# A change to a kernel

A Trainium2 kernel in raw Bass. Each change is traced through the code before it is run; then its result is given, and at the end why.

## The inputs

From the reference program:

~~~python
D_MODEL = 1024
BATCH = 1
SEQ = 256
DEPTH = 2
DEC_BATCH = 8
DEC_SEQ = 8
PAST_LEN = 2048
PAGE_SIZE = 128
MIX_WIDTH = D_MODEL
SGU_HEADS = 4
SGU_WIDTH = MIX_WIDTH // 2
SGU_HEAD_DIM = SGU_WIDTH // SGU_HEADS
CHUNK = 128
POOL_WINDOWS = (2, 4, 8, 16)
POOL_GROUPS = len(POOL_WINDOWS)
POOL_WIDTH = MIX_WIDTH - SGU_WIDTH
POOL_GROUP_DIM = POOL_WIDTH // POOL_GROUPS
POOL_BUF = max(POOL_WINDOWS) - 1
IN_WIDTH = 2 * SGU_WIDTH + POOL_WIDTH
D_FF = 7 * D_MODEL // 2
N_EXPERTS = 8
TOP_K = 2
N_DENSE = (DEPTH + 1) // 2
N_MOE = DEPTH // 2
EPS = 1e-6
kernel_name = 'hybrid_sgu_pool_adaln_decoder_step'
_drawn_inputs = setup_inputs
def setup_inputs(seed: int = 0) -> dict:
    key = jax.random.key(seed)
    ks = jax.random.split(key, 32)
    f32 = jnp.float32
    nrm = lambda k, shape, s: jax.random.normal(k, shape, f32) * s
    gain = lambda k, shape: 1.0 + nrm(k, shape, 0.02)
    return {
        'x_prompt': nrm(ks[0], (BATCH, SEQ, D_MODEL), 1.0),
        'x_sample': nrm(ks[1], (DEC_BATCH, DEC_SEQ, D_MODEL), 1.0),
        'state_pool': nrm(ks[2], (DEPTH, DEC_BATCH, POOL_BUF, POOL_WIDTH), 1.0),
        'c_prompt': nrm(ks[3], (BATCH, D_MODEL), 1.0),
        'c_sample': nrm(ks[4], (DEC_BATCH, D_MODEL), 1.0),
        'norm1_g': gain(ks[5], (DEPTH, D_MODEL)),
        'norm2_g': gain(ks[6], (DEPTH, D_MODEL)),
        'ada_w': nrm(ks[7], (DEPTH, D_MODEL, 6 * D_MODEL), 0.5 * D_MODEL ** -0.5),
        'ada_b': nrm(ks[8], (DEPTH, 6 * D_MODEL), 0.02),
        'w_in': nrm(ks[9], (DEPTH, D_MODEL, IN_WIDTH), D_MODEL ** -0.5),
        'v_norm_g': gain(ks[10], (DEPTH, SGU_WIDTH)),
        'v_norm_b': nrm(ks[11], (DEPTH, SGU_WIDTH), 0.02),
        'sgu_w': nrm(ks[12], (DEPTH, SGU_HEADS, CHUNK, CHUNK), CHUNK ** -0.5),
        'sgu_b': 1.0 + nrm(ks[13], (DEPTH, SGU_HEADS, CHUNK), 0.1),
        'pool_w': nrm(ks[14], (DEPTH, POOL_GROUPS, POOL_GROUP_DIM, POOL_GROUP_DIM), POOL_GROUP_DIM ** -0.5),
        'pool_scale': 1.0 + nrm(ks[15], (DEPTH, POOL_WIDTH), 0.1),
        'branch_a_g': gain(ks[16], (DEPTH, SGU_WIDTH)),
        'branch_b_g': gain(ks[17], (DEPTH, POOL_WIDTH)),
        'w_out': nrm(ks[18], (DEPTH, MIX_WIDTH, D_MODEL), MIX_WIDTH ** -0.5),
        'ffn_w1': nrm(ks[19], (N_DENSE, D_MODEL, D_FF), D_MODEL ** -0.5),
        'ffn_w3': nrm(ks[20], (N_DENSE, D_MODEL, D_FF), D_MODEL ** -0.5),
        'ffn_w2': nrm(ks[21], (N_DENSE, D_FF, D_MODEL), D_FF ** -0.5),
        'router_w': nrm(ks[22], (N_MOE, D_MODEL, N_EXPERTS), D_MODEL ** -0.5),
        'moe_w1': nrm(ks[23], (N_MOE, N_EXPERTS, D_MODEL, D_FF), D_MODEL ** -0.5),
        'moe_w3': nrm(ks[24], (N_MOE, N_EXPERTS, D_MODEL, D_FF), D_MODEL ** -0.5),
        'moe_w2': nrm(ks[25], (N_MOE, N_EXPERTS, D_FF, D_MODEL), D_FF ** -0.5),
        'final_g': gain(ks[26], (D_MODEL,)),
    }
def setup_inputs(seed=0):
    import zlib
    import numpy as np
    out = dict(_drawn_inputs(seed))
    spreads = {}
    factors = {'norm2_g': 3.449,
     'v_norm_g': 2.907,
     'v_norm_b': 2.82,
     'branch_a_g': 6.145,
     'branch_b_g': 6.316,
     'final_g': 2.777}
    for name, (base, spread) in spreads.items():
        noise = np.random.default_rng([zlib.crc32(name.encode()), seed]).standard_normal(out[name].shape)
        drawn = base * np.exp(spread * noise) if base else spread * noise
        out[name] = __import__('jax').numpy.asarray(drawn.astype(out[name].dtype))
    for name, factor in factors.items():
        out[name] = (out[name] * factor).astype(out[name].dtype)
    return out
~~~

## The kernel

This version passes the check below. Parts that the changes do not touch are left out, as marked.

~~~python
from contextlib import ExitStack
import numpy as np
import concourse.bass as bass
import concourse.mybir as mybir
F32 = mybir.dt.float32
F32R = mybir.dt.float32r
I32 = mybir.dt.int32
U32 = mybir.dt.uint32
ALU = mybir.AluOpType
ACT = mybir.ActivationFunctionType
AX = mybir.AxisListType
P = 128
D = 1024
KD = D // P
DEPTH = 2
NP_TOK = 256
NSEQ = 8
TS = 8
NS_TOK = NSEQ * TS
T = NP_TOK + NS_TOK
VBLK = (0, P, T - P)
BLK = [P, P, NS_TOK]
NBLK = len(BLK)
ROWS = 1 + NSEQ
NMOD = 6 * KD
QROWS = 32
H = 4
# ... lines 28 to 34 stand in the diff
KB = B // P
NSTEP = DFF // B
E = 8
EPS = 1e-6
NV = 84
R_N1, R_N2, R_ADAB, R_PS, R_AG, R_BG, R_FG = 0, 8, 16, 64, 68, 72, 76
RAW = 6
SPL = 3
EXTRA_MAX = 4
NI = E + EXTRA_MAX
AHEAD = 2
PAD = 4
N_IN, N_OUT, N_FFN = 6, 4, 6 * NSTEP
GROUP_COLS = 4 * B
GROUPS = [(0, 0, 4), (0, 0, 4), (0, 1, 8), (0, 2, 8), (1, 0, 8), (1, 1, 8), (1, 2, 8)]
GROUP_AT = [sum(n for _, _, n in GROUPS[:g]) for g in range(len(GROUPS) + 1)]
FIRST_A, FIRST_B = 0, 1
SELF_A, SELF_B = [2, 5], [3, 6]
NEXT = 4
def mixer_parts(l):
    n_ada = 2 * (N_IN if l == 0 else N_IN - 1)
    parts = []
    for j in range(N_IN):
        parts += [("in", l, 1), ("ada", 2 if 2 * j < n_ada else 0)]
    if l == 0:
        parts[1], parts[2] = parts[2], parts[1]
    more = 2 if l == 0 else 0
    parts += [("out", l, 1), ("ada", more), ("out", l, 1), ("ada", more), ("out", l, 2)]
# ... lines 63 to 72 left out
START, START_S = {}, {}
# ... lines 74 to 89 left out
S_OUT = [START_S["out", l] for l in range(DEPTH)]
S_FFN = START_S["ffn", 0]
U_FFN = U_OF_SPLIT[S_FFN + 2] - 2
def build_program(nc):
    shapes = {
        'x_prompt': (1, NP_TOK, D), 'x_sample': (NSEQ, TS, D), 'state_pool': (DEPTH, NSEQ, BUF, HALF),
        'c_prompt': (1, D), 'c_sample': (NSEQ, D), 'norm1_g': (DEPTH, D), 'norm2_g': (DEPTH, D),
        'ada_w': (DEPTH, D, 6 * D), 'ada_b': (DEPTH, 6 * D), 'w_in': (DEPTH, D, 3 * HALF),
        'v_norm_g': (DEPTH, HALF), 'v_norm_b': (DEPTH, HALF), 'sgu_w': (DEPTH, H, P, P), 'sgu_b': (DEPTH, H, P),
# ... lines 99 to 103 left out
    out_shapes = [(1, NP_TOK, D), (NSEQ, TS, D), (DEPTH, 1, BUF, HALF), (DEPTH, NSEQ, BUF, HALF),
                  (DEPTH, 1, P, HALF), (DEPTH, NSEQ, TS, HALF)]
# ... lines 106 to 113 left out
def write_program(nc, ctx, d, o):
    def sb(name, shape, dt=F32):
        return ctx.enter_context(nc.sbuf_tensor(name, shape, dt))
# ... lines 117 to 141 left out
        return out
    (h_hi, h_lo, g_hi, g_lo), (xs_hi, xs_lo, gt_hi, gt_lo, gt2_hi, gt2_lo, slot_sel, scale_row, shift_row) = views(
        "split", F32R,
        [(KD, T), (KD, T), (KB, T), (KB, T)],
        [(KD, P), (KD, P), (KB, P), (KB, P), (KB, P), (KB, P), (D,), (D,), (D,)])
    scale_row, shift_row = scale_row.bitcast(F32), shift_row.bitcast(F32)
    slot_row = scale_row[:, 0:NBLK * P]
    ey_hi, ey_lo = (v.rearrange("p k c -> p (k c)") for v in (xs_hi, xs_lo))
    x = sb("x", [P, KD, T])
    hf = sb("hf", [P, KD, T])
    sq = hf
    yb = hf[:, H:KD, :]
    rstd = sb("rstd", [P, T])
    stdt = rstd
    mod = sb("mod", [P, DEPTH, NMOD, ROWS])
    gain = sb("gain", [P, DEPTH, 2, KD, ROWS])
    modrow = sb("modrow", [P, B])
    cT = sb("cT", [P, KD, QROWS])
    ident = sb("ident", [P, P])
    ones = sb("ones", [P, P])
    below = sb("below", [P, P])
    iota = sb("iota", [P, P])
    eps = sb("eps", [P, 1])
    (vng, vnb, pw, gw, gs), (x_tok,) = views(
        "mix", F32, [(HALF,), (HALF,), (H, P), (DEPTH, H, P), (DEPTH, H, NS_TOK)], [(NBLK, D)])
    pp = sb("pp", [P, H, PADP + NP_TOK])
    sp_ = sb("sp_", [P, DEPTH, H, NSEQ, BUF + TS])
# ... lines 169 to 175 stand in the diff
    smp = sb("smp", [P, 2, NS_TOK])
    rw = sb("rw", [P, KD, E])
    logit = sb("logit", [P, NBLK, E])
    top = sb("top", [P, NBLK, 8])
    topi = sb("topi", [P, NBLK, 8], U32)
    topf = sb("topf", [P, NBLK, 8])
    pos = sb("pos", [P, 2, NBLK])
    gate = sb("gate", [P, 2, NBLK])
    dtop = sb("dtop", [P, NBLK])
    etop = sb("etop", [P, NBLK])
    pidx = sb("pidx", [P, 1])
    eoff = sb("eoff", [P, E])
    tab = sb("tab", [P, EXTRA_MAX + 1])
    inj = sb("inj", [P, EXTRA_MAX, E])
    inj2 = sb("inj2", [P, EXTRA_MAX, E])
    table = sb("table", [P, EXTRA_MAX + 2], I32)
    idx_now = sb("idx_now", [P, 1], U32)
    rwg = sb("rwg", [P, KD, E])
    s_rows = sb("s_rows", [P, E])
    s_sel = sb("s_sel", [P, NS_TOK])
    s_tok = sb("s_tok", [P, 2, E])
    tok_ss = sb("tok_ss", [P, 2, NBLK])
    tok_sb = sb("tok_sb", [P, NBLK])
    tok_sd = sb("tok_sd", [P, NBLK])
    tok_rs = sb("tok_rs", [P, NBLK])
    own0 = sb("own0", [P, NBLK])
    run0 = sb("run0", [P, PAD + E])
# ... lines 203 to 210 left out
    ((x_sq, xtok, gw_raw, gs_raw, buf_raw), (uT, v_gelu, v_norm, wa, wb, wsa, wsb), (facc, zero_rows, _, silu_t),
     (htok, xs_tok, e_silu, e_g, e_y, gt2s, oh, chosen, over1, posn, tmpe, own, later_by,
      thr, tokid, at_least, item_id, item_no, slot_no,
      idx_f, posi_f, dsum, y_ss, y_sd, y_rs, later, sooner, place, part, y_gate)) = views(
        "plain", F32,
        [(H * T,), (NBLK, D), (DEPTH * H, P), (DEPTH * H, P), (DEPTH, HALF)],
        [(H, T), (NBLK, HALF), (NBLK, HALF), (H, PADP + NP_TOK), (H, PADP + NP_TOK),
         (H, NSEQ, BUF + TS), (H, NSEQ, BUF + TS)],
# ... lines 219 to 226 left out
    hrow = hf[:].rearrange("p a b -> p (a b)")
# ... lines 228 to 232 left out
    xs_scaled = hf[:, :, NP_TOK:T]
    mrow = gt2s[:, 0:3 * P].rearrange("p (j c) -> p j c", c=P)
    scale_s, shift_s = e_y[0:NS_TOK], pp[:].rearrange("p a b -> p (a b)")[0:NS_TOK, 0:D]
# ... lines 236 to 242 left out
    vrow = pst[0:NV, 0:DEPTH * P].rearrange("p (a b) -> p a b", b=P)
    NEWROWS = NS_TOK + BUF
    sps = hrow[:, 0:H * NEWROWS].rearrange("p (h t) -> p h t", t=NEWROWS)
    iota_i = rstd[:, 0:P].bitcast(I32)
    ps = ctx.enter_context(nc.psum_tensor("ps", [P, 8, 512], F32))
# ... lines 248 to 271 left out
    mod_add = sem("mod_add")
# ... lines 273 to 291 left out
    gate_mm = sem("gate_mm")
    ya_done = sem("ya_done")
# ... lines 294 to 365 left out
    layer_in = sem("layer_in")
# ... lines 367 to 380 left out
    def _(sp):
# ... lines 382 to 400 left out
        def load_out(l, j):
            load(U_OF_SPLIT[S_OUT[l] + j], wblock(d['w_out'][l], *OUT_ORDER[j]))
        def load_mixer(l):
            for j in range(N_IN):
# ... lines 405 to 408 left out
                elif 1 <= j < N_IN - 1:
                    load_ada(SELF_B[l], 2 * j - 2, 2 * j)
            for j in range(N_OUT):
                load_out(l, j)
                if l == 0 and j < 2:
                    load_ada(SELF_B[l], 2 * j + 4, 2 * j + 6)
# ... lines 415 to 418 left out
        sp.dma_start(xtok[0:NS_TOK, 2, :], d['x_sample'].rearrange("b t d -> (b t) d")).then_inc(x_in, 16)
# ... lines 420 to 447 left out
        for j, (wide, narrow) in enumerate(((scale_row, scale_s), (shift_row, shift_s), (gt2p, gt2s[0:NS_TOK]))):
            by_row = d['mod_rows'][j].rearrange("(k r) c -> r k c", r=ROWS)
            sp.dma_start(wide.rearrange("p (k c) -> p k c", c=P), by_row[0].partition_broadcast(P)).then_inc(rows_in, 16)
            for b in range(NSEQ):
                sp.dma_start(narrow[b * TS:(b + 1) * TS].rearrange("p (k c) -> p k c", c=P),
                             by_row[1 + b].partition_broadcast(TS)).then_inc(rows_in, 16)
# ... lines 454 to 464 left out
                    put(4 - 6 + j, src, s)
            for j, src in enumerate(step_units(*w, NSTEP)):
                put(4 + 6 * (NSTEP - 1) + j, src)
        sp.wait_ge(plain_used, n_plain)
        with sp.Fori(0, E) as e:
            load_item(e, e)
        sp.wait_ge(routed, 1)
        n_items = sp.value_load(table[0:1, EXTRA_MAX:EXTRA_MAX + 1], min_val=E, max_val=E + EXTRA_MAX)
        with sp.If(n_items > E):
            with sp.Fori(E, n_items) as i:
                ex = sp.value_load(table[0:1, bass.ds(i - E, 1)], min_val=0, max_val=E - 1)
                load_item(i, ex)
            sp.nop()
        for b in range(NBLK):
            n = BLK[b]
            sp.wait_ge(y_done, b + 1)
            dst = o[0][0, b * P:(b + 1) * P, :] if b < 2 else o[1].rearrange("b t d -> (b t) d")
            sp.dma_start(dst, y1[b][0:n]).then_inc(y_stored, 16)
        sp.wait_ge(y_stored, 16 * NBLK)
        sp.wait_ge(stored, 16 * DEPTH * 3)
        sp.wait_ge(v_stored, 16 * DEPTH * 2)
    @block.gpsimd
    def _(gp):
        steps = [0]
        def step(ins):
            steps[0] += 1
            ins.then_inc(pool_step, 1)
# ... lines 492 to 498 stand in the diff
        g.memset(cT[:], 0.0).then_inc(c_zero, 1)
        step(g.memset(ident[:], 0.0))
        step(g.affine_select(out=ident[:], in_=ident[:], compare_op=ALU.not_equal, fill=1.0, base=0,
                             pattern=[[-1, P]], channel_multiplier=1))
        g.memset(ones[:], 1.0)
        step(g.memset(eps[:], EPS))
        g.nop().then_inc(const, 1)
        g.affine_select(out=below[:], in_=ones[:], compare_op=ALU.is_gt, fill=0.0, base=0,
                        pattern=[[1, P]], channel_multiplier=-1)
        step(g.iota(iota_i[:], pattern=[[1, P]], base=0, channel_multiplier=0))
        step(g.tensor_copy(iota[:], iota_i[:]))
        step(g.iota(idx_now[:].bitcast(I32), pattern=[[1, 1]], base=0, channel_multiplier=1))
        step(g.tensor_copy(pidx[:], idx_now[:].bitcast(I32)))
        g.memset(pp[:, :, 0:PADP], 0.0)
        g.memset(tok_ss[:], 1.0)
        g.memset(tok_sd[:], 1.0)
        g.memset(upto[:], 0.0)
        g.memset(run0[:], 0.0)
        g.memset(run1[:], 0.0)
        g.memset(run2[:], 0.0)
        g.memset(logit[:], 0.0).then_inc(zeroed, 1)
        g.memset(idx_now[:], 0).then_inc(y_free, 1)
        step(g.memset(gs_raw, 0.0))
        for b in range(NSEQ):
            for l in range(DEPTH):
                gp.dma_start(gs_raw[b * TS:(b + 1) * TS, l * H:(l + 1) * H, NS_TOK + b * TS:NS_TOK + (b + 1) * TS],
                             d['sgu_w'][l, :, 0:TS, 0:TS].rearrange("h t s -> t h s")).then_inc(aux_in, 16)
        gp.wait_ge(row_out, 1)
        gp.dma_start(buf_raw[0:NSEQ * BUF], d['state_pool'].rearrange("l b r c -> (b r) l c")).then_inc(aux_in, 16)
        load_layer(0)
        for l in range(DEPTH):
            gp.dma_start(o[3][l, :, 0:BUF - TS, :], d['state_pool'][l, :, TS:BUF, :]).then_inc(stored, 16)
        gp.wait_ge(prep_cp, 6)
        step(g.affine_select(out=gw[:], in_=gw[:], compare_op=ALU.is_ge, fill=0.0, base=0,
                             pattern=[[0, DEPTH * H], [1, P]], channel_multiplier=-1))
        g.affine_select(out=gs[:], in_=gs[:], compare_op=ALU.is_ge, fill=0.0, base=P - NS_TOK,
                        pattern=[[0, DEPTH * H], [1, NS_TOK]], channel_multiplier=-1).then_inc(masked, 1)
        for l in range(DEPTH):
            gp.wait_ge(p_out, 2 * (l + 1))
            ssrc = sp_[:, l]
            for j, w in enumerate(WIN):
                sdst, half = (wsb if j % 2 else wsa), w // 2
                ins = g.tensor_tensor(sdst[:, j:, :, w - 1:], ssrc[:, j:, :, w - 1:],
                                      ssrc[:, j:, :, w - 1 - half:BUF + TS - half], ALU.add)
                if j < 3:
                    step(ins)
                ssrc = sdst
            ins.then_inc(win_s, 1)
            gp.wait_ge(v_done, l + 1)
            gp.dma_start(o[4][l, 0], v_norm[:, 1, :]).then_inc(v_stored, 16)
            gp.dma_start(o[5][l].rearrange("b t c -> (b t) c"), v_norm[NS_TOK:P, 2, :]).then_inc(v_stored, 16)
            gp.wait_ge(st_cp, l + 1)
# ... lines 551 to 557 stand in the diff
                gp.wait_ge(v_stored, 32 * (l + 1))
                step(g.memset(zero_rows, 0.0))
                for e in range(E - 1, NI):
                    gp.dma_start(d['item_rows'][e * P:(e + 1) * P, :], zero_rows).then_inc(zero_out, 16)
        for k in range(0, KD, 2):
            gp.wait_ge(x_new, 2 * KD // 2 + k // 2 + 1)
            g.tensor_tensor(xs_scaled[:, k:k + 2, :].rearrange("p k (b t) -> p k b t", t=TS),
                            x[:, k:k + 2, NP_TOK:T].rearrange("p k (b t) -> p k b t", t=TS),
                            gain[:, 1, 1, k:k + 2, 1:ROWS].unsqueeze(3).to_broadcast([P, 2, NSEQ, TS]),
                            ALU.mult).then_inc(xs_scale, 1)
        for b in range(NBLK):
            n = BLK[b]
            gp.wait_ge(tok_cp, b + 1)
            gp.dma_start(d['tok_rows'][b * P:b * P + n, :], htok[0:n, b, :]).then_inc(tok_out, 16)
        gp.dma_start(fgain, d['final_g'].partition_broadcast(P)).then_inc(fg_in, 16)
        def fetch():
            gp.indirect_dma_start(xs_tok, None, d['tok_rows'],
                                  bass.IndirectOffsetOnAxis(ap=idx_now[:, 0:1], axis=0)).then_inc(gath, 16)
        gp.wait_ge(idx_ready, 1)
        gp.wait_ge(tok_out, 16 * NBLK)
        fetch()
        gp.wait_ge(counted, 1)
        n_items = gp.value_load(table[0:1, EXTRA_MAX:EXTRA_MAX + 1], min_val=E, max_val=NI)
        gp.wait_ge(xs_tr, 2)
        gp.wait_ge(idx_ready, 2)
        step(g.tensor_copy(idx_now[:], idx[:, 1:2]))
        fetch()
        with gp.Fori(0, n_items - 1) as i:
# ... lines 586 to 604 left out
        gp.dma_start(slot_row, d['slot_rows'].rearrange("p b -> (p b)").partition_broadcast(P)).then_inc(slots_in, 16)
# ... lines 606 to 611 left out
    def _(act):
# ... lines 613 to 644 left out
        def first_std():
# ... lines 646 to 655 left out
            a.activation(v_std[0:NS_TOK, 2:3], v_mv[0:NS_TOK, 2, 0:1], ACT.Sqrt, scale=1.0 / D,
                         bias=eps[0:NS_TOK]).then_inc(std_ready, 1)
# ... lines 658 to 668 left out
        def norm_affine(l, which):
            n = 2 * l + which
            for b in range(KD // 2):
                act.wait_ge(scaled, 4 * n + b + 1)
                for k in (2 * b, 2 * b + 1):
                    a.activation(hf[:, k, 0:NP_TOK], hf[:, k, 0:NP_TOK], ACT.Identity,
# ... lines 675 to 677 left out
                a.activation(h_hi[:, 2 * b:2 * b + 2, 0:T], hf[:, 2 * b:2 * b + 2, :], ACT.Copy).then_inc(hhi, 1)
        def first_affine(b0):
            for b in range(b0, b0 + 2):
                act.wait_ge(scaled, b + 1)
                for k in (2 * b, 2 * b + 1):
                    a.activation(hf[:, k, 0:NP_TOK], hf[:, k, 0:NP_TOK], ACT.Identity,
                                 scale=gain[:, 0, 0, k, 0:1], bias=mod[:, 0, k, 0:1]).then_inc(affine, 1)
                act.wait_ge(affine, 2 * b + 2)
                a.activation(h_hi[:, 2 * b:2 * b + 2, 0:T], hf[:, 2 * b:2 * b + 2, :], ACT.Copy).then_inc(hhi, 1)
        def mix_hi(l, k0, n_mix):
            for k in range(0, H, 2):
                act.wait_ge(mixed, n_mix + k // 2 + 1)
                a.activation(h_hi[:, k0 + k:k0 + k + 2, 0:T], hf[:, k0 + k:k0 + k + 2, :], ACT.Copy).then_inc(mixed_hi, 1)
# ... lines 691 to 694 left out
        def project_in(l):
# ... lines 696 to 701 left out
            a.activation(pp[:, :, PADP:], ps[:, 0:H, 0:NP_TOK], ACT.Copy).then_inc(p_out, 1)
            for gi in range(H):
                a.activation(sp_[:, l, gi, :, BUF:], ps[:, gi, NP_TOK:T].rearrange("p (b t) -> p b t", t=TS),
                             ACT.Copy)
            a.activation(sps[:, :, 0:NS_TOK], ps[:, 0:H, NP_TOK:T], ACT.Copy)
            a.activation(sps[:, :, NS_TOK:], ps[:, 0:H, NP_TOK - BUF:NP_TOK], ACT.Copy).then_inc(p_out, 1)
# ... lines 708 to 719 left out
            a.activation(pst[0:NEWROWS], ps[0:NEWROWS, 1, :], ACT.Copy).then_inc(st_cp, 1)
# ... lines 721 to 725 left out
            for k in range(0, H, 2):
                a.activation(uT[:, k:k + 2, :], yb[:, k:k + 2, :], ACT.Square).then_inc(sq_ready, 1)
            act.wait_ge(v_var, l + 1)
            a.activation(v_std[:], v_mv[:, :, 1], ACT.Sqrt, bias=eps[:]).then_inc(v_sd, 1)
            if l:
                ada_rows(SELF_B[1])
            std(4 * l + 1, 4, HALF)
            a.activation(etop[:, 0:1], eps[:], ACT.Gelu_apprx_tanh)
            hi_to(S_OUT[l] + 1)
        def mixer(l):
            act.wait_ge(split_used, S_IN[l] + N_IN)
            a.activation(uT[:], ps[:, 0:H, 0:T], ACT.Gelu_apprx_tanh).then_inc(u_out, 1)
# ... lines 738 to 743 left out
            hi_to(S_OUT[l] + 2)
            if l == 0:
                ada_rows(SELF_B[0])
            hi_to(S_OUT[l] + 3)
            act.wait_ge(ya_done, l + 1)
            for k in range(0, H, 2):
                a.activation(sq[:, k:k + 2, :], uT[:, k:k + 2, :], ACT.Square).then_inc(sq_ready, 1)
            std(4 * l + 2, 0, HALF)
            mix_hi(l, 0, 4 * l + 2)
            hi_to(S_OUT[l] + N_OUT)
# ... lines 754 to 823 left out
        a.activation(s_tok[0:NS_TOK, 1, :], ps[0:NS_TOK, 7, E:2 * E], ACT.Copy).then_inc(s_cp, 1)
# ... lines 825 to 898 left out
    def _(ve):
# ... lines 900 to 902 left out
        def step(ins):
            steps[0] += 1
            ins.then_inc(dve, 1)
            ve.wait_ge(dve, steps[0])
# ... lines 907 to 915 left out
        def lo_to(s):
            while cur[0] < s:
                lo(cur[0])
                cur[0] += 1
# ... lines 920 to 933 left out
        step(v.reciprocal(v_rstd[0:NS_TOK, 2:3], v_std[0:NS_TOK, 2:3]))
# ... lines 935 to 940 left out
        def weights_in(l):
            ve.wait_ge(prep_tr, 11 + 2 * l)
            ins = v.tensor_copy(gw[:, l], ps[:, 4, :].rearrange("p (h t) -> p h t", t=P))
            if l == 0:
                ins = v.tensor_copy(gs[:], ps[:, 5, :].rearrange("p (l h t) -> p l h t", l=DEPTH, t=NS_TOK))
            ins.then_inc(prep_cp, 1)
            ve.wait_ge(prep_tr, 12 + 2 * l)
            v.tensor_copy(sp_[:, l, :, :, 0:BUF],
                          ps[:, 6, 0:H * NSEQ * BUF].rearrange("p (g b r) -> p g b r", g=H, r=BUF)).then_inc(prep_cp, 1)
        def ada_add(g):
            ve.wait_ge(row_tr, g + 1)
            l, part, _ = GROUPS[g]
            chunks = slice(2 * KD * part, 2 * KD * (part + 1))
            biases = vec[:, l, R_ADAB + 2 * KD * part:R_ADAB + 2 * KD * (part + 1)]
            if g > FIRST_B:
                rows = ps[:, TURN_BANK[g], :].rearrange("p (m j r) -> p j m r", m=4, j=4)[:, :, :, 0:ROWS]
                v.tensor_tensor(mod[:, l, chunks, :].rearrange("p (j m) r -> p j m r", m=4), rows,
                                biases.rearrange("p (j m) -> p j m", m=4).unsqueeze(3).to_broadcast([P, 4, 4, ROWS]),
# ... lines 959 to 963 left out
            step(v.tensor_tensor(out, rows[:, 0, :, :, 0:ROWS], bias.unsqueeze(3).to_broadcast([P, 2, 4, ROWS]), ALU.add))
            v.tensor_tensor(out, out, rows[:, 1, :, :, 0:ROWS], ALU.add).then_inc(mod_add, 1)
        def first_gain(half):
            ve.wait_ge(mod_add, half + 1)
            k = 4 * half
            step(v.scalar_tensor_tensor(out=gain[:, 0, 0, k:k + 4], in0=mod[:, 0, KD + k:KD + k + 4, :], scalar=1.0,
                                        in1=vec[:, 0, R_N1 + k:R_N1 + k + 4].unsqueeze(2).to_broadcast([P, 4, ROWS]),
                                        op0=ALU.add, op1=ALU.mult))
        def ada_gain(l, which):
            ve.wait_ge(mod_add, (SELF_B[l] if which else NEXT) + 1)
            r = (R_N1, R_N2)[which]
            c = (3 * which + 1) * KD
            step(v.scalar_tensor_tensor(out=gain[:, l, which], in0=mod[:, l, c:c + KD, :], scalar=1.0,
                                        in1=vec[:, l, r:r + KD].unsqueeze(2).to_broadcast([P, KD, ROWS]),
# ... lines 978 to 981 left out
        def norm_scale(k):
            step(v.tensor_tensor(hf[:, k:k + 2, :], x[:, k:k + 2, :],
                                 rstd[:].unsqueeze(1).to_broadcast([P, 2, T]), ALU.mult))
        def norm(l, which):
# ... lines 986 to 988 left out
            def scale_pair(b):
# ... lines 990 to 992 left out
                smp_v = hf[:, k:k + 2, NP_TOK:T].rearrange("p k (b t) -> p k b t", t=TS)
                gn = gain[:, l, which, k:k + 2, 1:ROWS].unsqueeze(3).to_broadcast([P, 2, NSEQ, TS])
                sh = mod[:, l, 3 * KD * which + k:3 * KD * which + k + 2, 1:ROWS].unsqueeze(3).to_broadcast(
                    [P, 2, NSEQ, TS])
                step(v.tensor_tensor(smp_v, smp_v, gn, ALU.mult))
                v.tensor_tensor(smp_v, smp_v, sh, ALU.add).then_inc(scaled, 1)
            def lo_pair(b):
# ... lines 1000 to 1002 left out
                v.tensor_tensor(h_lo[:, k:k + 2, 0:T], hf[:, k:k + 2, :], h_hi[:, k:k + 2, 0:T].bitcast(F32),
                                ALU.subtract).then_inc(h_ready, 1)
            if n == 0:
                for half in range(2):
                    ada_add(half)
                    first_gain(half)
                    scale_pair(2 * half)
                    scale_pair(2 * half + 1)
                    lo_to(S_IN[l] + 1 + half)
                    lo_pair(2 * half)
                    lo_pair(2 * half + 1)
                return
            scale_pair(0)
            scale_pair(1)
            lo_pair(0)
            scale_pair(2)
            lo_pair(1)
            scale_pair(3)
            lo_pair(2)
            lo_pair(3)
        def project_in(l):
            s = S_IN[l]
            if l == 0:
                lo_to(s + 2)
                weights_in(0)
            if l:
                lo_to(s + 2)
                ada_add(SELF_A[1])
# ... lines 1031 to 1037 stand in the diff
            if l:
                ve.wait_ge(v_stored, 32 * l)
            for j in range(NBLK * H):
                ins = v.bn_stats(v_stat[:, j, :], v_gelu[:, j // H, (j % H) * P:(j % H + 1) * P])
            step(ins)
            for j in range(NBLK * H):
                ins = v.bn_aggr(v_mv[:, j, :], v_stat[:, j, :])
            ins.then_inc(v_var, 1)
            lo_to(s + 6)
            ve.wait_ge(v_sd, l + 1)
            ve.wait_ge(layer_in, 64 * (l + 1))
            ve.wait_ge(v_var, l + 1)
            step(v.reciprocal(v_rstd[:], v_std[:]))
            for j in range(NBLK * H):
                cols = slice((j % H) * P, (j % H + 1) * P)
                ins = v.tensor_scalar(v_norm[:, j // H, cols], v_gelu[:, j // H, cols], v_mv[:, j, 0:1],
                                      v_rstd[:, j:j + 1], ALU.subtract, ALU.mult)
            step(ins)
            step(v.tensor_tensor(v_norm[:], v_norm[:], vng[:].unsqueeze(1).to_broadcast([P, NBLK, HALF]),
                                 ALU.mult))
            v.tensor_tensor(v_norm[:], v_norm[:], vnb[:].unsqueeze(1).to_broadcast([P, NBLK, HALF]),
                            ALU.add).then_inc(v_done, 1)
            if l == 0:
                ada_add(SELF_A[0])
            branch_scale(l, 4 * l + 2, yb, H, R_BG)
        def pooled(l):
            ve.wait_ge(p_out, 2 * (l + 1))
            n, src = PADP + NP_TOK, pp
# ... lines 1066 to 1076 left out
                                       in1=sp_[:, l, j, :, BUF:], op0=ALU.mult, op1=ALU.subtract)
                ins = v.tensor_tensor(first[:, j, :], ws[:, j, PADP:2 * PADP], rcnt[:, j, :], ALU.mult)
            step(ins)
            for j in range(H):
                dj = wb if j % 2 == 0 else wa
                ins = v.tensor_tensor(dj[:, j, PADP:2 * PADP], first[:, j, :], pp[:, j, PADP:2 * PADP], ALU.subtract)
            ins.then_inc(d_done, 1)
        def branch_scale(l, n_std, src, k0, row):
            ve.wait_ge(std_ready, n_std)
            step(v.reciprocal(rstd[:], stdt[:]))
            for k in range(H):
                ins = v.scalar_tensor_tensor(out=hf[:, k0 + k, :], in0=src[:, k, :],
                                             scalar=vec[:, l, row + k:row + k + 1], in1=rstd[:],
                                             op0=ALU.mult, op1=ALU.mult)
                if k % 2:
                    ins.then_inc(mixed, 1)
        def branch_lo(k0, n_mix):
            for k in range(0, H, 2):
                ve.wait_ge(mixed_hi, n_mix + k // 2 + 1)
                v.tensor_tensor(h_lo[:, k0 + k:k0 + k + 2, 0:T], hf[:, k0 + k:k0 + k + 2, :],
                                h_hi[:, k0 + k:k0 + k + 2, 0:T].bitcast(F32), ALU.subtract).then_inc(h_ready, 1)
        def mixer(l):
            if l:
                ada_add(SELF_B[1])
                ada_gain(l, 1)
                ve.wait_ge(rw_in, 16)
                v.tensor_tensor(rwg[:], rw[:], gain[:, 1, 1, :, 0:1].to_broadcast([P, KD, E]),
# ... lines 1104 to 1112 stand in the diff
            branch_scale(l, 4 * l + 3, uT, 0, R_AG)
            branch_lo(0, 4 * l + 2)
        pairs = [0]
        def residual_part(l, mod_chunk, k, src):
            gt = mod[:, l, mod_chunk + k:mod_chunk + k + 2, :]
            for q in range(2):
                v.scalar_tensor_tensor(out=x[:, k + q, 0:NP_TOK], in0=src[:, q, 0:NP_TOK], scalar=gt[:, q, 0:1],
                                       in1=x[:, k + q, 0:NP_TOK], op0=ALU.mult, op1=ALU.add)
            step(v.tensor_tensor(smp[:].rearrange("p k (b t) -> p k b t", t=TS),
                                 src[:, :, NP_TOK:T].rearrange("p k (b t) -> p k b t", t=TS),
                                 gt[:, :, 1:ROWS].unsqueeze(3).to_broadcast([P, 2, NSEQ, TS]), ALU.mult))
            step(v.tensor_tensor(x[:, k:k + 2, NP_TOK:T], x[:, k:k + 2, NP_TOK:T], smp[:], ALU.add))
        def residual(l, mod_chunk, k, src):
            gt = mod[:, l, mod_chunk + k:mod_chunk + k + 2, :]
            for q in range(2):
                v.scalar_tensor_tensor(out=x[:, k + q, 0:NP_TOK], in0=src[:, q, 0:NP_TOK], scalar=gt[:, q, 0:1],
                                       in1=x[:, k + q, 0:NP_TOK], op0=ALU.mult, op1=ALU.add)
            if pairs[0]:
                ve.wait_ge(x_new, pairs[0])
            step(v.tensor_tensor(smp[:].rearrange("p k (b t) -> p k b t", t=TS),
                                 src[:, :, NP_TOK:T].rearrange("p k (b t) -> p k b t", t=TS),
                                 gt[:, :, 1:ROWS].unsqueeze(3).to_broadcast([P, 2, NSEQ, TS]), ALU.mult))
            v.tensor_tensor(x[:, k:k + 2, NP_TOK:T], x[:, k:k + 2, NP_TOK:T], smp[:], ALU.add).then_inc(x_new, 1)
            pairs[0] += 1
        def project_out(l):
            s = S_OUT[l]
            lo_to(s + 4)
            for c in range(2):
                if l == 0:
                    lo_to(S_FFN + 1 + c)
# ... lines 1143 to 1151 left out
        for k in range(0, KD, 2):
            step(v.tensor_tensor(hf[:, k:k + 2, :], x[:, k:k + 2, :],
                                 ps[:, 0, 0:T].unsqueeze(1).to_broadcast([P, 2, T]), ALU.mult))
# ... lines 1155 to 1174 left out
        lo_to(s0 + 3)
        ada_add(NEXT)
        ada_gain(1, 0)
        lo_to(s0 + 6)
# ... lines 1179 to 1191 left out
        lo_to(cur[0] + 4)
        ffn_mul(s1 + 34, 7)
        lo_to(cur[0] + 1)
        ffn_lo(7, h_hi, h_lo)
        ffn_add(0, s1 + 35, 12)
        lo_to(cur[0] + 1)
# ... lines 1198 to 1210 left out
        lo_to(S_IN[1] + 1)
# ... lines 1212 to 1218 left out
        v.tensor_tensor(tokid[:], tokid[:], pidx[:, 0:1].unsqueeze(1).to_broadcast([P, 2, NBLK]), ALU.add)
# ... lines 1220 to 1222 left out
        v.tensor_copy(s_sel[0:ROWS].rearrange("p (b t) -> p b t", t=TS),
                      ident[0:ROWS, 1:ROWS].unsqueeze(2).to_broadcast([ROWS, NSEQ, TS]))
# ... lines 1225 to 1230 left out
        ve.wait_ge(rows_in, 16 * 3 * (1 + NSEQ))
        ve.wait_ge(v_stored, 32 * DEPTH)
        for half in range(2):
            cols = slice(half * HALF, (half + 1) * HALF)
# ... lines 1235 to 1259 left out
        for j in range(2):
            ins = v.tensor_tensor(oh[:, j], iota[:, 0:E].unsqueeze(1).to_broadcast([P, NBLK, E]),
                                  topf[:, :, j].unsqueeze(2).to_broadcast([P, NBLK, E]), ALU.is_equal)
# ... lines 1263 to 1265 left out
        v.tensor_tensor(upto[:, 2:, :], upto[:, 1:2, :].to_broadcast([P, 2, E]),
                        chosen[:, 1:2, :].to_broadcast([P, 2, E]), ALU.add).then_inc(chosen_r, 1)
# ... lines 1268 to 1271 left out
        step(v.scalar_tensor_tensor(out=own0[:], in0=ranks[:, 0:NBLK, 0], scalar=1.0, in1=chosen[:, :, 0],
                                    op0=ALU.add, op1=ALU.mult))
# ... lines 1274 to 1279 left out
        step(v.scalar_tensor_tensor(out=ext[:], in0=cnt[:], scalar=float(P), in1=ext2[:], op0=ALU.is_gt, op1=ALU.add))
# ... lines 1281 to 1286 left out
        step(v.scalar_tensor_tensor(out=eoff[:], in0=ebase[:], scalar=float(P), in1=later_by[:], op0=ALU.mult,
                                    op1=ALU.add))
        step(v.tensor_scalar(tab[:, EXTRA_MAX:], ext2[:, E - 1:E], float(E), None, ALU.add))
        v.tensor_copy(table[:, EXTRA_MAX:EXTRA_MAX + 1], tab[:, EXTRA_MAX:]).then_inc(counted, 1)
        v.tensor_tensor(posn[:], rank[:], own[:].unsqueeze(1).to_broadcast([P, NBLK, E]), ALU.add)
        step(v.scalar_tensor_tensor(out=over1[:], in0=rank[:], scalar=float(P),
                                    in1=eoff[:].unsqueeze(1).to_broadcast([P, NBLK, E]), op0=ALU.is_ge, op1=ALU.mult))
        step(v.tensor_tensor(posn[:], posn[:], over1[:], ALU.add))
        step(v.tensor_tensor(tmpe[:].rearrange("p (j b) e -> p j b e", j=2), oh[:],
                             posn[:].unsqueeze(1).to_broadcast([P, 2, NBLK, E]), ALU.mult))
        places = pos[:].rearrange("p j b -> p (j b)")
        step(v.tensor_reduce(places, tmpe[:], AX.X, ALU.add))
        step(v.tensor_tensor(at_least[:], places.unsqueeze(2).to_broadcast([P, 2 * NBLK, NI + 3]),
                             thr[:].unsqueeze(1).to_broadcast([P, 2 * NBLK, NI + 3]), ALU.is_ge))
        v.tensor_tensor(item_id[:], at_least[:, :, 0:NI + 2], at_least[:, :, 1:NI + 3], ALU.subtract)
        step(v.tensor_reduce(item_no[:], at_least[:, :, 1:NI + 3], AX.X, ALU.add))
        step(v.scalar_tensor_tensor(out=slot_no[:], in0=item_no[:], scalar=-float(P), in1=places,
                                    op0=ALU.mult, op1=ALU.add))
        v.tensor_tensor(item_id[:], item_id[:], tokid[:].rearrange("p j b -> p (j b)").unsqueeze(2).to_broadcast(
# ... lines 1306 to 1309 left out
        def xs_split_lo(n):
            for half in range(2):
                part_k = slice(half * KB, (half + 1) * KB)
# ... lines 1313 to 1324 left out
        item = iota[:, 0:EXTRA_MAX].unsqueeze(2).to_broadcast([P, EXTRA_MAX, E])
        v.tensor_tensor(inj[:], item, ebase[:].unsqueeze(1).to_broadcast([P, EXTRA_MAX, E]), ALU.is_ge)
        step(v.tensor_tensor(inj2[:], ext2[:].unsqueeze(1).to_broadcast([P, EXTRA_MAX, E]), item, ALU.is_gt))
        step(v.tensor_tensor(inj[:], inj[:], inj2[:], ALU.mult))
        step(v.tensor_tensor(inj[:], inj[:], iota[:, 0:E].unsqueeze(1).to_broadcast([P, EXTRA_MAX, E]), ALU.mult))
# ... lines 1330 to 1404 left out
        for c in range(2):
            cols = slice(c * B, (c + 1) * B)
# ... lines 1407 to 1430 left out
    def _(pe):
        t_ = nc.tensor
# ... lines 1433 to 1455 left out
        def ada_tr(g):
            pe.wait_ge(row_out, g + 1)
            if g >= 1:
                pe.wait_ge(mod_add, g)
            for m in range(4):
                ins = t_.transpose(ps[:, TURN_BANK[g], m * P:(m + 1) * P], modrow[:, m * P:(m + 1) * P], ident[:])
            ins.then_inc(row_tr, 1)
        def sum_squares(n_sq, k0, k1, bank, of=sq):
            for k in range(k0, k1):
                if k % 2 == 0:
                    pe.wait_ge(sq_ready, n_sq + (k - k0) // 2 + 1)
                ins = t_.matmul(ps[:, bank, 0:T], ones[:], of[:, k, :], start=(k == k0), stop=(k == k1 - 1))
            ins.then_inc(ssum, 1)
# ... lines 1469 to 1483 left out
        for b in range(NBLK):
            n = BLK[b]
            ins = t_.matmul(ps[:, 0, b * P:b * P + n], ones[0:n, :], diag[0:n, b, 0:n], start=True, stop=True)
# ... lines 1487 to 1489 left out
        ada_tr(FIRST_A)
        ada(FIRST_B, 0, 3)
        def weights_tr(l):
            if l == 0:
                pe.wait_ge(aux_in, 16 * (2 * NSEQ + 1))
# ... lines 1495 to 1500 left out
            if l == 0:
                for h in range(DEPTH * H):
                    ins = t_.transpose(ps[:, 5, h * NS_TOK:(h + 1) * NS_TOK], gs_raw[0:NS_TOK, h, :],
                                       ident[0:NS_TOK, 0:NS_TOK])
# ... lines 1505 to 1507 left out
            n = NSEQ * BUF
# ... lines 1509 to 1514 left out
        def project_in(l):
            s = S_IN[l]
            for c in range(3):
                for r in range(2):
# ... lines 1519 to 1525 left out
                    if l == 0 and j == 5:
                        ada_tr(SELF_A[0])
# ... lines 1528 to 1533 left out
                    if l and j >= 2:
                        ada(SELF_B[1], 2 * j - 4, 2 * j - 2)
# ... lines 1536 to 1539 left out
                    if j == 3:
                        pe.wait_ge(d_done, l + 1)
                        pe.wait_ge(layer_in, 64 * (l + 1))
# ... lines 1543 to 1551 left out
                    if j == 5:
                        sum_squares(12 * l, 0, H, 4, uT)
                    if l and j == 2:
                        pe.wait_ge(mod_add, SELF_A[1] + 1)
                    wh, wl = unit(s + 2 * c + r)
                    for k in range(KB):
                        kk = r * KB + k
                        if l == 0 and j == 0 and k == 2:
                            ada(FIRST_B, 3, 4)
                        if l == 0 and j == 0 and k == 3:
                            ada_tr(FIRST_B)
                        if l == 1 and j == 1 and k == 2:
                            ada_tr(SELF_A[1])
                        if c == 0:
                            pe.wait_ge(h_ready, 12 * l + kk // 2 + 1)
                        if c == 1:
                            for b in range(NBLK):
                                tk = slice(VBLK[b], VBLK[b] + P)
                                ins = mm3(ps[:, 4 + b, :], h_hi[:, kk, tk], h_lo[:, kk, tk], wh[:, k, :], wl[:, k, :],
                                          kk == 0, kk == KD - 1)
                        else:
                            for m in range(4):
                                mc = slice(m * P, (m + 1) * P)
                                out = ps[:, m, 0:T]
                                t_.matmul(out, wh[:, k, mc], h_hi[:, kk, 0:T], start=(kk == 0), stop=False)
                                t_.matmul(out, wh[:, k, mc], h_lo[:, kk, 0:T], start=False, stop=False)
                                ins = t_.matmul(out, wl[:, k, mc], h_hi[:, kk, 0:T], start=False, stop=(kk == KD - 1))
                    ins.then_inc(split_used, 1)
        def state_rows(l):
            for gi in range(H):
                ins = t_.transpose(ps[0:NEWROWS, 1, gi * P:(gi + 1) * P], sps[:, gi, :], ident[:])
# ... lines 1583 to 1597 stand in the diff
            dj, djs = (wb, wsb) if gi % 2 == 0 else (wa, wsa)
            out = ps[:, POOL_BANK[gi], :]
            t_.matmul(out[:, 0:NP_TOK], pw[:, gi, :], dj[:, gi, PADP:], start=True, stop=True)
            t_.matmul(out[:, NP_TOK:T], pw[:, gi, :], djs[:, gi, :, BUF:], start=True, stop=True).then_inc(pool_mm, 1)
        def mod_rows():
            pe.wait_ge(gain_ready, 1)
            for j in range(3):
                t_.transpose(ps[0:KD * ROWS, 6, j * P:(j + 1) * P], mod_cols[j], ident[:])
            for k in range(KD):
                ins = t_.matmul(ps[0:ROWS, 6, 3 * P:3 * P + E], mod[:, 1, 3 * KD + k, :], rw[:, k, :], start=(k == 0),
                                stop=(k == KD - 1))
            ins.then_inc(rows_tr, 1)
        def mixer(l):
            if l:
                ada_tr(SELF_B[1])
            else:
                ada(SELF_B[0], 2, 4)
            pe.wait_ge(masked, 1)
            pe.wait_ge(v_done, l + 1)
            pe.wait_ge(u_out, l + 1)
            for h in range(H):
                mix_gate(l, h)
                if l and h == 0:
                    mod_rows()
                if l == 0 and h < 2:
                    ada(SELF_B[0], 2 * h + 4, 2 * h + 6)
        def project_out(l):
            s = S_OUT[l]
            if l:
                pe.wait_ge(mod_add, SELF_B[1] + 1)
                pe.wait_ge(rows_cp, 2)
            else:
                pe.wait_ge(mod_add, SELF_A[0] + 1)
                pe.wait_ge(row_out, SELF_B[0] + 1)
            for q, (r, c) in enumerate(OUT_ORDER):
                wh, wl = unit(s + q)
                if q == 1:
                    pe.wait_ge(std_ready, 4 * l + 3)
                    pe.wait_ge(mod_add, SELF_B[l] + 1)
                pe.wait_ge(h_ready, 12 * l + (6 if r else 8))
                def product(k, m):
                    kk = r * KB + k
                    mc = slice(m * P, (m + 1) * P)
                    out = ps[:, 4 * c + m, 0:T]
                    t_.matmul(out, wh[:, k, mc], h_hi[:, kk, 0:T], start=(r == 1 and k == 0), stop=False)
                    t_.matmul(out, wh[:, k, mc], h_lo[:, kk, 0:T], start=False, stop=False)
# ... lines 1644 to 1654 stand in the diff
                    for m in range(4):
                        for k in range(KB):
                            ins = product(k, m)
                        if m == 1:
                            ins.then_inc(half_out, 1)
                ins.then_inc(split_used, 1)
        project_in(0)
        mixer(0)
        project_out(0)
        pe.wait_ge(x_new, 2)
        sum_squares(4, 0, KD, 0)
        pe.wait_ge(x_new, 4)
        ada(NEXT, 0, 6)
        def up(wh, wl, r, bank0, fresh=False, turn=None):
            for k in range(KB):
                kk = r * KB + k
                if turn is not None and k == 2:
                    ada_tr(turn)
                if fresh:
                    pe.wait_ge(h_ready, 8 + kk // 2 + 1)
                for m in range(4):
                    mc = slice(m * P, (m + 1) * P)
                    out = ps[:, bank0 + m, 0:T]
                    t_.matmul(out, wh[:, k, mc], h_hi[:, kk, 0:T], start=(kk == 0), stop=False)
                    t_.matmul(out, wh[:, k, mc], h_lo[:, kk, 0:T], start=False, stop=False)
                    ins = t_.matmul(out, wl[:, k, mc], h_hi[:, kk, 0:T], start=False, stop=(kk == KD - 1))
            ins.then_inc(split_used, 1)
        def down(wh, wl, bank0, gh=g_hi, gl=g_lo):
            for k in range(KB):
                for m in range(4):
                    mc = slice(m * P, (m + 1) * P)
# ... lines 1686 to 1722 left out
        for m in range(4):
            mc = slice(m * P, (m + 1) * P)
# ... lines 1725 to 1732 left out
        sum_squares(8, 0, KD, 0)
# ... lines 1734 to 1755 left out
        t_.matmul(ps[:, 7, 0:E], ident[0:ROWS, 0:1].to_broadcast([ROWS, P]), s_rows[0:ROWS], start=True, stop=True)
        t_.matmul(ps[0:NS_TOK, 7, E:2 * E], s_sel[0:ROWS], s_rows[0:ROWS], start=True,
# ... lines 1758 to 1762 left out
        for k in range(KD):
            if k % 2 == 0:
                pe.wait_ge(xs_scale, k // 2 + 1)
            ins = t_.matmul(ps[0:NS_TOK, 6, 2 * E:3 * E], xs_scaled[:, k, :], rw[:, k, :], start=(k == 0),
# ... lines 1767 to 1770 left out
        last = slice(0, NS_TOK)
        t_.matmul(ps[:, 0, 0:(NBLK + 1) * E], ones[:], upto[:].rearrange("p b e -> p (b e)"), start=True, stop=False)
        t_.matmul(ps[:, 0, 0:2 * E], below[:], chosen[:, 0:2, :].rearrange("p b e -> p (b e)"), start=False, stop=False)
        t_.matmul(ps[:, 0, 2 * E:3 * E], below[last, :], chosen[last, 2, :], start=False, stop=False)
        t_.matmul(ps[:, 0, 3 * E:4 * E], ones[last, :], chosen[last, 2, :], start=False, stop=True).then_inc(rank_mm, 1)
# ... lines 1776 to 1847 left out
        for b in range(NBLK):
# ... lines 1849 to 1854 left out
            for c in range(2):
                cols, sel = slice(c * B, (c + 1) * B), slot_sel[:, b * P:b * P + n]
# ... lines 1857 to 1868 left out
~~~

## The check

Each version is built for the chip and then run in the instruction-level simulator with its race detector on. The run must end, and the outputs must be finite and agree with the reference within bounds. A version can fail by a data race, a semaphore race, a deadlock, NaN or inf, wrong values, a read of memory that it has not written, or a refusal by the build. The simulator fills memory that was never written with NaN and refuses most reads of bytes that still belong to an earlier tile.

## Change 1, to the kernel above

~~~diff
--- before.py
+++ after.py
@@ -28,7 +28,6 @@
 HALF = 512
 BUF = 15
 WIN = (2, 4, 8, 16)
-BIAS_ROW = 96
 PADP = 16
 DFF = 3584
 B = 512
@@ -169,7 +168,7 @@
     rcnt = sb("rcnt", [P, H, PADP])
     first = sb("first", [P, H, PADP])
     pst = sb("pst", [P, HALF])
-    g_bias = pst[BIAS_ROW:BIAS_ROW + 1].rearrange("p (h t) -> p h t", t=P)
+    g_bias = sb("g_bias", [P, H, P])
     v_stat = sb("v_stat", [P, NBLK * H, 6])
     v_std = sb("v_std", [P, NBLK * H])
     v_rstd = sb("v_rstd", [P, NBLK * H])
@@ -492,7 +491,8 @@
             gp.wait_ge(pool_step, steps[0])
         def load_layer(l):
             gp.dma_start(pw[:], d['pool_w'][l].rearrange("g c e -> c g e")).then_inc(layer_in, 16)
-            gp.dma_start(g_bias, d['sgu_b'][l:l + 1]).then_inc(layer_in, 16)
+            gp.dma_start(g_bias[:].rearrange("p h t -> p (h t)"),
+                         d['sgu_b'][l].rearrange("h t -> (h t)").partition_broadcast(P)).then_inc(layer_in, 16)
             gp.dma_start(vng[:], d['v_norm_g'][l].partition_broadcast(P)).then_inc(layer_in, 16)
             gp.dma_start(vnb[:], d['v_norm_b'][l].partition_broadcast(P)).then_inc(layer_in, 16)
         g = nc.gpsimd
@@ -551,7 +551,7 @@
             gp.dma_start(o[2][l, 0], pst[NS_TOK:NS_TOK + BUF]).then_inc(stored, 16)
             gp.dma_start(o[3][l, :, BUF - TS:, :], pst[0:NS_TOK]).then_inc(stored, 16)
             if l + 1 < DEPTH:
-                gp.wait_ge(gate_mm, l + 1)
+                gp.wait_ge(ya_done, l + 1)
                 gp.wait_ge(pool_mm, H * (l + 1))
                 load_layer(l + 1)
                 gp.wait_ge(f_silu, 1)
@@ -1031,7 +1031,8 @@
             lo_to(s + 3)
             if l == 0:
                 weights_in(1)
-            lo_to(s + 4)
+            if l == 0:
+                lo_to(s + 4)
             pooled(l)
             lo_to(s + 5)
             ve.wait_ge(v_out, l + 1)
@@ -1104,9 +1105,17 @@
                                 ALU.mult).then_inc(gain_ready, 1)
             lo_to(S_OUT[l] + 1)
             branch_lo(H, 4 * l)
+            lo_to(S_OUT[l] + 2)
+            ve.wait_ge(gate_mm, l + 1)
+            gated = hf[:, 0:H, :]
+            v.tensor_tensor(gated[:, :, 0:NP_TOK].rearrange("p h (n t) -> p h n t", t=P),
+                            ps[:, 0:H, 0:NP_TOK].rearrange("p h (n t) -> p h n t", t=P),
+                            g_bias[:].unsqueeze(2).to_broadcast([P, H, 2, P]), ALU.add)
+            step(v.tensor_tensor(gated[:, :, NP_TOK:T].rearrange("p h (n t) -> p h n t", t=TS),
+                                 ps[:, 0:H, NP_TOK:T].rearrange("p h (n t) -> p h n t", t=TS),
+                                 g_bias[:, :, 0:TS].unsqueeze(2).to_broadcast([P, H, NSEQ, TS]), ALU.add))
+            v.tensor_tensor(uT[:], uT[:], gated, ALU.mult).then_inc(ya_done, 1)
             lo_to(S_OUT[l] + 3)
-            ve.wait_ge(gate_mm, l + 1)
-            v.tensor_tensor(uT[:], uT[:], ps[:, 0:H, 0:T], ALU.mult).then_inc(ya_done, 1)
             if l == 0:
                 ada_add(SELF_B[0])
                 ada_gain(l, 1)
@@ -1583,15 +1592,9 @@
             ins.then_inc(st_tr, 1)
         def mix_gate(l, h):
             hc = slice(h * P, (h + 1) * P)
-            bias_one = ones[BIAS_ROW:BIAS_ROW + 1, :]
-            t_.matmul(ps[:, h, 0:NP_TOK], bias_one, g_bias[:, h, :].unsqueeze(1).to_broadcast([1, 2, P]), start=True,
-                      stop=False)
             for n in range(2):
-                t_.matmul(ps[:, h, n * P:(n + 1) * P], v_norm[:, n, hc], gw[:, l, h, :], start=False, stop=(n == 1))
-            tk = slice(NP_TOK, T)
-            t_.matmul(ps[:, h, tk], bias_one, g_bias[:, h, 0:TS].unsqueeze(1).to_broadcast([1, NSEQ, TS]),
-                      start=True, stop=False)
-            ins = t_.matmul(ps[:, h, tk], v_norm[NS_TOK:P, 2, hc], gs[NS_TOK:P, l, h, :], start=False, stop=True)
+                t_.matmul(ps[:, h, n * P:(n + 1) * P], v_norm[:, n, hc], gw[:, l, h, :], start=True, stop=True)
+            ins = t_.matmul(ps[:, h, NP_TOK:T], v_norm[NS_TOK:P, 2, hc], gs[NS_TOK:P, l, h, :], start=True, stop=True)
             if h == H - 1:
                 ins.then_inc(gate_mm, 1)
         def mix_pool(l, gi):
@@ -1644,11 +1647,11 @@
                     return t_.matmul(out, wl[:, k, mc], h_hi[:, kk, 0:T], start=False, stop=(r == 0 and k == KB - 1))
                 if q < N_OUT - 1:
                     for k in range(KB):
-                        if q == 0 and k == 2:
+                        if l == 0 and q == 0 and k == 2:
+                            ada_tr(SELF_B[0])
+                        if q == 0 and k == 3:
                             pe.wait_ge(ya_done, l + 1)
                             sum_squares(12 * l + 2, 0, H, 0)
-                            if l == 0:
-                                ada_tr(SELF_B[0])
                         for m in range(4):
                             ins = product(k, m)
                 else:
~~~

### Trace

Step 1. Hunks in order.
- `BIAS_ROW` goes away. Its remaining uses in the printed code are also removed.
- `g_bias` changes from one row of `pst` to its own tensor `[P, H, P]` in F32, 2048 bytes per partition.
- `load_layer` broadcasts `sgu_b[l]` to all 128 partitions, still adding 16 to `layer_in`.
- The refill of layer l+1 waits for `ya_done` in place of `gate_mm`.
- In VectorE `project_in`, `lo_to(s + 4)` is now only for l == 0.
- In VectorE `mixer`, the bias is added from PSUM banks 0..3 into `hf[:, 0:H, :]`, then multiplied into `uT`, ahead of `lo_to(S_OUT[l] + 3)`.
- `mix_gate` drops the bias matmuls; each product has start and stop True.
- In PE `project_out`, `ada_tr(SELF_B[0])` moves ahead of the wait for `ya_done`, which moves to k == 3.

Step 2. The bias load. Does the new shape agree? The source `(h t)` is 4*128 = 512 values, broadcast to `[128, 512]`; the destination is `g_bias` viewed as `p (h t)`, 512 per row. `load_layer` still issues four DMAs, so `layer_in` gains 64 per layer, as in `ve.wait_ge(layer_in, 64 * (l + 1))`. VectorE passes that wait in `project_in`, before `mixer` reads `g_bias`. That line closes the first read. The space total cannot be formed, since many `views` lines are left out.

Step 3. The refill. Does `load_layer(1)` overwrite bytes still in use? `g_bias` is read by two VectorE adds. The second is inside `step`, and the multiply that follows increments `ya_done`; VectorE is a strict FIFO by the Trainium skill's PSUM page. `pw` is covered by `pool_mm`, and `vng`/`vnb` by the earlier `v_done`. `gp.wait_ge(ya_done, l + 1)` closes it. That increment does not depend on Pool's later work, so no cycle appears.

Step 4. `lo_to(s + 4)` dropped for l = 1. Could PE starve? `lo_to(s + 5)` follows `pooled` and runs the skipped split. PE at j == 3 waits for `d_done`, which `pooled` supplies after `p_out`; `p_out` is ACT's evacuation of the first column group, units s and s+1. Neither needs the lo part of s+3. No cycle in the printed lines.

Step 5. The scratch `gated = hf[:, 0:H, :]`. Who else holds those bytes? `sps` is `hrow[:, 0:4*79]`, 316 columns inside `hf[:, 0]`. PE reads it in `state_rows`; Pool's wait for `st_cp` follows from that. The call site of `state_rows` is left out, but TensorE's matmuls complete in program order, so if it lies in `project_in`, `gate_mm` covers it. The upper half `yb` is untouched. ACT's `Square` into `sq[:, k:k+2]` comes after `act.wait_ge(ya_done, l + 1)`, hence after the multiply has read `gated`. The adds themselves finish before the multiply because of `step`.

Step 6. Operand legality. The prompt add is `[P, 4, 2, 128]` with one PSUM input and one SBUF input, and the sample add `[P, 4, 8, 8]`; three free dims, as in the printed `[P, 2, NSEQ, TS]` operations. The indices give `g_bias[h, t]` for each chunk n and each sequence b, as the removed bias matmuls did. The multiply reads two SBUF tensors, both starting at partition 0, so there is no quadrant mismatch.

Step 7. `mix_gate`. Does start=True three times in one bank lose anything? Columns 0..127, 128..255 and 256..319 are each one matmul. The Trainium skill's PSUM page says that first_mm clears the bits of the bank, not the data, so finished columns keep their values. All 320 columns are written. This holds.

Step 8. The moved transpose, l = 0. Before:
`pe.wait_ge(ya_done, l + 1)`, `sum_squares(12 * l + 2, 0, H, 0)`, `ada_tr(SELF_B[0])`.
Now at k == 2 comes `ada_tr(SELF_B[0])`, and only at k == 3 the wait. Which bank does it write? `SELF_B[0]` is 3, and the target is `ps[:, TURN_BANK[3], m * P:(m + 1) * P]` for m = 0..3, one whole bank. The table `TURN_BANK` is left out, so the question is whether the printed lines fix it.

At q == 0, `product` writes `ps[:, 4 * c + m, 0:T]` for m = 0..3. With c = 0 it would have overwritten gate banks 0..3 at k = 0 before `ya_done` in the passing version too, and `sum_squares` would then have restarted bank 0 over an open group. So q == 0 has c = 1: banks 4..7, all open from k = 0 with later k still to be added. A transpose over columns 0..511 of any of these would destroy a partial sum in the passing kernel. Bank 0 is also excluded: the old order wrote the sum of squares there immediately before, with no wait for its reader. That leaves bank 1, 2 or 3. The wait at q == 1, `pe.wait_ge(mod_add, SELF_B[l] + 1)`, before the second product takes over banks 0..3, agrees.

Step 9. Are banks 1..3 free at k == 2? They hold the gate result, which VectorE reads in `ps[:, 0:H, 0:NP_TOK]` and `ps[:, 0:H, NP_TOK:T]` before `ya_done`. What can hold PE back until those reads end?
- `row_out` >= 4: ACT's `ada_rows(SELF_B[0])` precedes `act.wait_ge(ya_done, l + 1)`, so it does not imply the reads.
- `mod_add` >= 3: the third is `ada_add(SELF_A[0])` in VectorE `project_in`, earlier.
- `h_ready` >= 6: 4 from the norm plus 2 from `branch_lo(H, 0)`, which precedes the adds.
- `unit(s + 0)`: its lo part is made by `lo_to(S_OUT[0] + 1)`, also earlier.

None follows the adds. After `gate_mm`, PE runs two k of products (2*4*3 = 24 matmuls) and then transposes into a gate bank, while VectorE first does `lo_to(S_OUT[0] + 2)`, which can itself wait for ACT, then two adds over four banks. PE's write and VectorE's read of the same bank are unordered. The PSUM page calls overlap of a TensorE write and a VectorE read in one bank and quadrant a collision; a write that lands first would also replace gate values.

Step 10. The rest of that hunk: for l = 1 no transpose occurs, and moving the wait to k == 3 only delays `sum_squares`; bank 0 is still taken after `ya_done`. `ya_done` does not need PE beyond `gate_mm`, so no deadlock.

Step 11. Weighing. The unordered pair in step 9 exists in layer 0 on every schedule, whatever the timing, and the race detector should meet it before any output comparison. Wrong values are the second possibility if the write wins silently. The other places closed or showed no fault in the printed lines. The forecast is a data race on the gate bank that `TURN_BANK[3]` names.

Verdict before the run: it fails with a data race (chance of passing: 6 in 100).

### Result

The version failed with a data race.

~~~text
PsumBankConflict: PSUM bank conflict (core 0): PE WRITE(ps) and the earlier DVE READ(ps) both use PSUM bank 1, partitions 0-31, and nothing orders them: the earlier instruction is DVE instruction #124 and engine PE is only synchronized with DVE instructions through #121.
Prior Instruction I-1667 : DVE TensorTensor out=[dt.float32@hf_set+256:[[2560, 128], [320, 4], [1, 64]]] in=[dt.float32@ps_set+256:[[4096, 128], [512, 4], [1, 64]], dt.float32@g_bias_set:[[512, 128], [128, 4], [0, 8], [1, 8]]] op=AluOpType.add  update:S[dve]++1
Current Instruction I-3243 :  PE Matmult wait:S[mod_add]>=3 out=[dt.float32@ps_set+512:[[4096, 128], [1, 128]]] in=[dt.float32@ident_set:[[128, 128], [1, 128]], dt.float32@modrow_set:[[512, 128], [1, 128]]] start_tensor_calc=True stop_tensor_calc=True is_transpose=True tile_size=(128, 128) tile_position=(0, 0) 
~~~

## Trying a fix

Step 9 found this. The earlier DVE read is #124, the sample-column add of `gated`; the current PE transpose is `ada_tr(SELF_B[0])` into bank 1, synchronized only through #121. It must follow `ya_done`, so it moves behind that existing wait, still ahead of `sum_squares`.

~~~diff
--- before.py
+++ after.py
@@ -1648,8 +1648,8 @@
                 if q < N_OUT - 1:
                     for k in range(KB):
-                        if l == 0 and q == 0 and k == 2:
-                            ada_tr(SELF_B[0])
                         if q == 0 and k == 3:
                             pe.wait_ge(ya_done, l + 1)
+                            if l == 0:
+                                ada_tr(SELF_B[0])
                             sum_squares(12 * l + 2, 0, H, 0)
                         for m in range(4):
~~~

`ya_done` is incremented by the multiply that follows both adds, so the transpose is ordered after every gate read. Its row comes from `ada_rows(SELF_B[0])`, which ACT runs before its own wait for `ya_done`, so no cycle appears. No count, bank or space total changes. The remaining risk is a second fault hidden by the stop: the new use of `hf[:, 0:H, :]`, the layer-1 order of `lo_to`, or the refill of `g_bias`. The traced orders make these unlikely. Chance of passing: 87 in 100.

The patched version passed the check.

The run confirms that the order through `ya_done` clears the check; the patched version was not run on a chip. It cures the fault and gives up the transpose's early start at k == 2. "It must follow `ya_done`" is too strong: the PSUM reads end with the "step(v.tensor_tensor(gated" add, and the multiply reads none. The other hunks passed together; none was tested alone.

## Why change 1 failed

The deciding rule is from the Trainium skill's PSUM page: TensorE writing and VectorE reading one bank and quadrant at once raise `PSUM_COLLISION`, with wrong read data. On a chip the failing version could go wrong that way if the two overlap, and a transpose landing first would replace gate values. Before the change, `ada_tr` stood after the `ya_done` wait, and the multiply that incremented `ya_done` itself read the banks.

The trace in hindsight. The forecast was right, and for the right cause. Steps 8 and 9 decided it, and both hold. The message settles the bank that step 8 left open. Step 8 worked around the left-out `TURN_BANK` by inference; step 5 rested on the unseen call of `state_rows`, step 4 on the unseen split ring and step 2 on unseen sizes. The patched version passes with the bias, refill and `lo_to` hunks unchanged, which settles them together, for the check only.

To carry over. When a PE write into a PSUM bank is moved ahead of a semaphore wait, list the other engines' last reads and writes in the same bank and quadrants, and check that a remaining wait, direct or through a third engine, puts the PE write after them. A wait met by an earlier instruction of such an engine does not cover its later accesses.
